# Gated pooling, convolution and memory attention with normalised residual output projection

A Trainium2 kernel in raw Bass for eight cores, and a series of changes to it. Each change is traced through the code, then its result is given.

The kernel normalises the input into `HT`, multiplies it by streamed weight chunks into the PSUM tiles `PZ` and `PS`, and combines the evacuated units with gates into `CCA`, `CCB` and `CCC`. The Pool queue refills six 4096-byte weight slots in the order that a recording pass wrote down, while ScalarE and VectorE do the gates, pooling, convolution, layer norm and softmax. The output projection walks 512-column blocks with weights in the twelve `WO` buffers, adds the residual from `XR`, and handles the last two blocks tile by tile with earlier columns read back into `YF`. Many tiles share SBUF bytes. `Sched` keeps the last writers and readers of every `Buf` together with its aliases, and places semaphore waits before each instruction.

## The inputs

The reference program's inputs, by name, type and shape, before any split over the cores:

~~~text
x_prompt: float32 [4, 2048, 4096]
mem_prompt: float32 [4, 256, 4096]
x_sample: float32 [128, 4, 4096]
cache_mem_k: float32 [1, 128, 256, 4, 256]
cache_mem_v: float32 [1, 128, 256, 4, 256]
state_pool: float32 [1, 128, 15, 1536]
state_conv: float32 [1, 128, 30, 1536]
norm_g: float32 [1, 4096]
mem_norm_g: float32 [1, 4096]
w_in: float32 [1, 4096, 9728]
w_mem_k: float32 [1, 4096, 1024]
w_mem_v: float32 [1, 4096, 1024]
w_pool: float32 [1, 4, 384, 384]
pool_scale: float32 [1, 1536]
w_dw: float32 [1, 31, 1536]
b_dw: float32 [1, 1536]
conv_ln_g: float32 [1, 1536]
conv_ln_b: float32 [1, 1536]
w_pw: float32 [1, 1536, 1536]
w_out: float32 [1, 4096, 4096]
final_norm_g: float32 [4096]
~~~

## The kernel

This version passes the check below. Parts that the changes do not touch are left out, as marked.

~~~python
import contextlib
import collections
import numpy as np
import concourse.bass as bass
import concourse.mybir as mybir
from concourse.bass_utils import run_bass_kernel_spmd
F32 = mybir.dt.float32
BF16 = mybir.dt.bfloat16
AF = mybir.ActivationFunctionType
ALU = mybir.AluOpType
AX = mybir.AxisListType
ENGS = ("pe", "act", "dve", "pool", "sp")
NCORES = 8
D = 4096
NPR = 1024
NH = 32
NS = 64
NT = NPR + NH + NS
W = NPR + NS
EPS = 1e-6
POOLW = (2, 4, 8, 16)
C_G, C_MG, C_PSC, C_BDW, C_LNG, C_LNB, C_WDW, C_INV, C_END = 0, 32, 64, 76, 88, 100, 112, 484, 548
U_U, U_GA, U_V, U_GG, U_GB, U_Q, U_GC = 0, 12, 24, 36, 48, 60, 68
NSLOT = 6
EUW = NH + NPR + 16 * 19
NBLK = 8
NLAST = 2
BASE = 16512
TOP = 229344
TRACE = False
class Buf:
    def __init__(self, name, spans=(), psum=False):
        self.name = name
        self.spans = list(spans)
        self.psum = psum
        self.w = []
        self.r = []
        self.dsem = None
        self.alias = []
class Sched:
    def __init__(self, nc, stack):
        self.nc = nc
        self.stack = stack
        self.h = {"pe": nc.tensor, "act": nc.scalar, "dve": nc.vector, "pool": nc.gpsimd, "sp": nc.sync}
        self.sems = {}
        self.cnt = {}
        self.known = {e: {} for e in ENGS}
        self.nsem = 0
        self.nbuf = 0
        self.bufs = []
        self.t = {e: 0.0 for e in ENGS}
    def buf(self, name, spans=(), psum=False):
        b = Buf(name, spans, psum)
        for o in self.bufs:
            if o.psum == psum and any(a < y and x < c for (a, c) in b.spans for (x, y) in o.spans):
                o.alias.append(b)
                b.alias.append(o)
        if b.spans:
            self.bufs.append(b)
        return b
    def _sem(self, key):
        if key not in self.sems:
            self.sems[key] = self.stack.enter_context(self.nc.semaphore("s%d" % self.nsem))
            self.nsem += 1
            self.cnt[key] = 0
        return self.sems[key]
    def _wait(self, eng, key, val):
        if self.known[eng].get(key, 0) >= val:
            return
        self.known[eng][key] = val
        self.h[eng].wait_ge(self.sems[key], val)
    def deps(self, eng, r, w):
        need = {}
        def add(ev):
            key, val, src = ev
            if src == eng and eng == "pe":
                return
            if val > need.get(key, 0):
                need[key] = val
# ... lines 80 to 94 left out
    def _mark(self, ev, r, w, wa):
        for b in r:
            b.r = [e for e in b.r if e[0] != ev[0]] + [ev]
        for b in w:
            b.w = [ev]
            b.r = []
        for b in wa:
            b.w = [e for e in b.w if e[0] != ev[0]] + [ev]
    def op(self, eng, fn, r=(), w=(), wa=(), t=0.0):
        self.deps(eng, r, tuple(w) + tuple(wa))
        key = ("eng", eng)
        sem = self._sem(key)
        self.cnt[key] += 1
        fn(self.h[eng]).then_inc(sem, 1)
        self._mark((key, self.cnt[key], eng), r, w, wa)
        self.t[eng] += t
    def dma(self, eng, fn, r=(), w=(), wa=(), sembuf=None):
        self.deps(eng, r, tuple(w) + tuple(wa))
        sb = sembuf or (w[0] if w else r[0])
        if sb.dsem is None:
            self.nbuf += 1
            sb.dsem = ("dma", sb.name, self.nbuf)
        sem = self._sem(sb.dsem)
        self.cnt[sb.dsem] += 16
        fn(self.h[eng]).then_inc(sem, 16)
        self._mark((sb.dsem, self.cnt[sb.dsem], "dma"), r, w, wa)
    def finish(self):
        for eng in ENGS:
            for key in list(self.cnt):
                if self.cnt[key] > 0:
                    self._wait(eng, key, self.cnt[key])
def build_program(loads_rec=None):
    nc = bass.Bass("TRN2", target_bir_lowering=False)
    def din(name, shape):
        return nc.dram_tensor(name, list(shape), F32, kind="ExternalInput").ap()
    def dout(name, shape):
        return nc.dram_tensor(name, list(shape), F32, kind="ExternalOutput").ap()
# ... lines 132 to 146 left out
    LD = {"in": w_in_d, "mk": w_mk_d, "mv": w_mv_d, "pw": w_pw_d, "ck": ck_d, "cv": cv_d}
# ... lines 148 to 154 left out
    with contextlib.ExitStack() as st:
        S = Sched(nc, st)
        ntile = [0]
        def raw(name, off, shape, dt):
            ntile[0] += 1
            n = 1
            for s_ in shape:
                n *= s_
            size = n * (4 if dt is F32 else 2)
            assert off % 32 == 0 and BASE + off + size <= TOP, (name, off, size, TOP - BASE)
            return nc.alloc_sbuf_tensor_at("%s_%d" % (name, ntile[0]), [128] + list(shape), dt, offset=BASE + off), size
        def at(name, off, shape, dt):
            t, size = raw(name, off, shape, dt)
            return t, S.buf(name, [(off, off + size)])
        HTS = 32 * NT * 2
        HT, _ = raw("HT", 0, [32, NT], BF16)
        HTb = [S.buf("HT%d" % i, [(kc * NT * 2 + i * 256, kc * NT * 2 + min(NT, i * 128 + 128) * 2) for kc in range(32)])
               for i in range(9)]
        o = HTS
        slot_o = o
        slots = [at("slot", o + 4096 * i, [2048], BF16) for i in range(NSLOT)]
        o += 4096 * NSLOT
        CS, CSb = at("CS", o, [C_END], F32)
        o += 2208
        IDB, IDb = at("IDB", o, [128], BF16)
        o += 256
        ONES, ONb = at("ONES", o, [128], BF16)
        o += 256
        NST, _ = raw("NST", o, [36], F32)
        NSTb = [S.buf("NST%d" % i) for i in range(11)]
        o += 160
        R = o
        R_SS = R + 26112
        R_YB = R + 34816
        R_AT = R + 73984
        R_Q = R + 87040
        R_EA = R + 99200
        R_HI = R + 107904
        R_LO = R + 110080
        R_END = R + 112000
        CCA = [at("CCA", R + 2176 * j, [W], BF16) for j in range(12)]
        SS, SSb = at("SS", R_SS, [W], F32)
        QS, _ = raw("QS", R_SS + 4352, [W], F32)
        QSb = [S.buf("QS%d" % h, [(R_SS + 4352 + 2176 * h, R_SS + 4352 + 2176 * h + 2176)]) for h in range(2)]
        YB = []
        YBb = []
        POS = [9, 10, 11, 3, 4, 5, 6, 7, 8, 0, 1, 2]
        def y_tile(j, p):
            oo = R_YB + 4352 * p
            return (raw("YB", oo, [W], F32)[0],
                    [S.buf("YB%d_0" % j, [(oo, oo + 2048)]), S.buf("YB%d_1" % j, [(oo + 2048, oo + 4096)]),
                     S.buf("YB%d_2" % j, [(oo + 4096, oo + 4352)])])
# ... lines 207 to 211 left out
        EU, _ = raw("EU", R_AT, [EUW], F32)
        EUp = S.buf("EUp", [(R_AT, R_AT + 4224)])
        EUs = S.buf("EUs", [(R_AT + 4224, R_AT + 5440)])
        TW = [at("TW", R_AT + 5440 * (1 + i), [EUW], F32) for i in range(2)]
        SGt, SGtb = at("SGt", R_AT + 5440 * 2, [W], F32)
        PL = [at("PL", R_AT + 16320 + 2176 * i, [W], BF16) for i in range(3)]
# ... lines 218 to 225 left out
        SGS = [at("SGS", R_END + 1024 + 256 * i, [NS], F32) for i in range(2)]
        HM, _ = raw("HM", R_YB + 5 * 4352, [32, 256], BF16)
        HMb = [S.buf("HM%d" % i, [(R_YB + 5 * 4352 + kc * 512 + i * 256, R_YB + 5 * 4352 + kc * 512 + i * 256 + 256)
                                  for kc in range(32)]) for i in range(2)]
        KST = [at("KST", R_END, [256], F32), at("KST", R_YB + 5 * 4352 + 16384, [256], F32)]
        XT = [at("XT", R, [D], F32), at("XT", R + 16384, [D], F32)]
        XN, XNb = [], []
        for i, oo in enumerate((R_YB + 4352, R_YB + 3 * 4352)):
            XN.append(raw("XN", oo, [D], BF16)[0])
            XNb.append([S.buf("XN%d_%d" % (i, h), [(oo + 4096 * h, oo + 4096 * h + 4096)]) for h in range(2)])
        IDF, IDFb = at("IDF", R_AT, [128], F32)
        q_off = [R_Q + 2176 * c for c in range(5)] + [R_HI, R_LO, R + 78336]
        QA, _ = raw("QA", q_off[0], [5, W], BF16)
        QB, _ = raw("QB", q_off[5], [2, W], BF16)
        QC, _ = raw("QC", q_off[7], [1, W], BF16)
        Qt = [QA[:, c, :] for c in range(5)] + [QB[:, 0, :], QB[:, 1, :], QC[:, 0, :]]
        Qb = [[S.buf("Q%d_%d" % (c, i), [(q_off[c] + 256 * i, q_off[c] + min(2176, 256 * i + 256))]) for i in range(9)] for c in range(8)]
        MU, MUb = at("MU", R_EA, [W], F32)
        RS, RSb = at("RS", R_EA + 4352, [W], F32)
        HI, HIb = at("HI", R_HI, [W], BF16)
        LO, LOb = at("LO", R_LO, [W], BF16)
        LNX = [at("LNX", R_SS + 2176 * POS[j], [W], BF16) for j in range(12)]
        CCB = [at("CCB", R + 52224 + 2176 * j, [W], BF16) for j in range(12)]
        c_off = [R + 80512] + q_off[0:7]
        CCC = [at("CCC", c_off[c], [W], BF16) for c in range(8)]
        SGB, SGBb = at("SGB", R + 82688, [W], F32)
        KT, KTb = at("KT", R_EA, [8, 256], BF16)
        PB, PBb = at("PB", R_EA + 4096, [4, 256], BF16)
        OS, OSb = at("OS", R_EA + 6144, [8, NS], F32)
        SM = [at("SM", R_EA + 8192 + 64 * i, [16], F32) for i in range(4)]
        PTS, PTSb = at("PTS", R + 97920, [8, NS], BF16)
        VB, VBb = at("VB", R_SS, [2, 1024], BF16)
        SGC = [at("SGC", R_SS + 4096 + 4352 * i, [W], F32) for i in range(2)]
        WO = [at("wo", R_SS + 16384, [8, 512], BF16)]
        WO += [at("wo", slot_o + 8192 * i, [8, 512], BF16) for i in range(3)]
        WO += [at("wo", 8192 * i, [8, 512], BF16) for i in (4, 5, 6, 7, 0, 1, 2, 3)]
        XR = [at("XR", R_EA + 2048 * i, [512], F32) for i in range(4)]
        YT = [at("YT", R + 82688 + 2048 * i, [512], F32) for i in range(2)]
        YT += [at("YT", 65536 + 2048 * i, [512], F32) for i in range(2)]
        JK, JKb = at("JK", 65536 + 4096, [512], BF16)
        SSQ, _ = raw("SSQ", 65536 + 5120, [9, 8], F32)
        SSQb = [S.buf("SSQ%d" % i, [(65536 + 5120 + 32 * i, 65536 + 5152 + 32 * i)]) for i in range(9)]
        SP2, SP2b = at("SP2", 65536 + 5568, [4], F32)
        R2, _ = raw("R2", 65536 + 5440, [32], F32)
        R2b = [S.buf("R2%d" % i, [(65536 + 5440, 65536 + 5568)]) if i == 0 else S.buf("R2%d" % i) for i in range(9)]
        YF = [at("YF", R_SS + 4096 * i, [1024], F32) for i in range(6)]
        FG, FGb = at("FG", slot_o, [D], F32)
        PZ = [st.enter_context(nc.psum_tensor("pz%d" % i, [128, 1024], F32)) for i in range(3)]
        PS = [st.enter_context(nc.psum_tensor("ps%d" % i, [128, 512], F32)) for i in range(2)]
        PZ16 = [t.bitcast(BF16) for t in PZ]
        PS16 = [t.bitcast(BF16) for t in PS]
        PZb = [S.buf("pz%d" % i, [(i * 4096, i * 4096 + 4096)], True) for i in range(3)]
        PSb = [S.buf("ps%d" % i, [(12288 + i * 2048, 14336 + i * 2048)], True) for i in range(2)]
        PO = [(PZ[i // 2][:, (i % 2) * 512:(i % 2) * 512 + 512], S.buf("po%d" % i, [(i * 2048, i * 2048 + 2048)], True))
              for i in range(6)]
        PO += [(PS[i][:, :], S.buf("po%d" % (6 + i), [(12288 + i * 2048, 14336 + i * 2048)], True)) for i in range(2)]
        rot = {"pz": 0, "ps": 0}
        def pz():
            i = rot["pz"] % 3
            rot["pz"] += 1
            return i
        def ps():
            i = rot["ps"] % 2
            rot["ps"] += 1
            return i
# ... lines 291 to 296 left out
        def w_fill():
            if recording:
                return
            while free_slots and wst["issue"] < len(loads):
                k = wst["issue"]
                wst["issue"] += 1
                name, i = loads[k]
                s = free_slots.popleft()
                load_slot[k] = s
                n = 1536 if name == "pw" else 2048
                S.dma("pool", lambda e: e.dma_start(out=slots[s][0][:, 0:n], in_=LD[name][i]), w=[slots[s][1]])
        def w_get(name, i):
            k = wst["get"]
            wst["get"] += 1
            if recording:
                rec.append((name, i))
                return k % NSLOT
            assert loads[k] == (name, i) and k in load_slot, (k, loads[k], name, i)
            return load_slot[k]
        def w_release(s):
            if recording:
                return
            free_slots.append(s)
            w_fill()
        def col(c):
            return CS[:, c:c + 1]
        def mm(out, lhsT, rhs, start, stop, r, w):
            n = 1
            for s_ in rhs.shape[1:]:
                n *= s_
            S.op("pe", lambda e: e.matmul(out, lhsT=lhsT, rhs=rhs, start=start, stop=stop), r=r, w=w, t=max(64, n) / 2400 + 0.0025)
        def sync_est(eng):
            S.t[eng] = max(S.t[eng], S.t["pe"])
        def act(out, in_, func, r, w, n, wa=(), **kw):
            S.op("act", lambda e: e.activation(out=out, in_=in_, func=func, **kw), r=r, w=w, wa=wa, t=n / 1200 + 0.25)
        def acopy(out, in_, r, w, n, wa=()):
            S.op("act", lambda e: e.copy(out=out, in_=in_), r=r, w=w, wa=wa, t=n / 1200 + 0.2)
        def tt(out, a, b, op, r, w, n, wa=()):
            S.op("dve", lambda e: e.tensor_tensor(out=out, in0=a, in1=b, op=op), r=r, w=w, wa=wa, t=n / 960 + 0.13)
        def ts(out, a, s1, s2, op0, op1, r, w, n, wa=()):
            if s2 is None:
                S.op("dve", lambda e: e.tensor_scalar(out=out, in0=a, scalar1=s1, scalar2=None, op0=op0), r=r, w=w, wa=wa, t=n / 960 + 0.13)
            else:
                S.op("dve", lambda e: e.tensor_scalar(out=out, in0=a, scalar1=s1, scalar2=s2, op0=op0, op1=op1), r=r, w=w, wa=wa,
                     t=n / 960 + 0.13)
        def stt(out, a, s, b, op0, op1, r, w, n, wa=()):
            S.op("dve", lambda e: e.scalar_tensor_tensor(out=out, in0=a, scalar=s, in1=b, op0=op0, op1=op1), r=r, w=w, wa=wa,
                 t=n / 960 + 0.13)
        bg = collections.deque()
        done = set()
        def bg_run(until):
            while bg and S.t["dve"] < until:
                try:
                    next(bg[0][1])
                except StopIteration:
                    done.add(bg[0][0])
                    bg.popleft()
        def bg_need(name):
            while bg and name not in done:
                try:
                    next(bg[0][1])
                except StopIteration:
                    done.add(bg[0][0])
                    bg.popleft()
        S.dma("sp", lambda e: e.dma_start(out=CS[:], in_=cs_d), w=[CSb])
        S.dma("sp", lambda e: e.dma_start(out=IDF[:], in_=id_d), w=[IDFb])
        S.op("dve", lambda e: e.tensor_copy(out=IDB[:], in_=IDF[:]), r=[IDFb], w=[IDb])
        S.op("dve", lambda e: e.memset(ONES[:], 1.0), w=[ONb])
        def norm_load(i, src, rows):
            b = i % 2
            S.dma("sp", lambda e: e.dma_start(out=XT[b][0][0:rows, :], in_=src), w=[XT[b][1]])
        def norm_scale(i, rows):
            b = i % 2
            xt, xtb, xn, xnb, nb = XT[b][0], XT[b][1], XN[b], XNb[b], NSTb[i]
            S.op("act", lambda e: e.activation(out=xn[0:rows, :], in_=xt[0:rows, :], func=AF.Square, accum_out=NST[0:rows, i:i + 1]),
                 r=[xtb], w=[xnb[0], xnb[1], nb])
            S.op("act", lambda e: e.activation(out=NST[0:rows, 12 + i:13 + i], in_=NST[0:rows, i:i + 1], func=AF.Sqrt, scale=1.0 / D, bias=EPS),
                 r=[nb], w=[nb])
            S.op("dve", lambda e: e.reciprocal(out=NST[0:rows, 24 + i:25 + i], in_=NST[0:rows, 12 + i:13 + i]), r=[nb], w=[nb])
# ... lines 376 to 379 left out
        def norm_transpose(i, rows, gcol, dst, dstb, c0, small):
            b = i % 2
            for q in range(4):
# ... lines 383 to 389 left out
                for k in range(8):
                    kc = q * 8 + k
                    S.op("pe", lambda e, k=k, kc=kc, tv=tv: e.transpose(out=tv[:, k, 0:rows], in_=XN[b][0:rows, kc * 128:(kc + 1) * 128],
                                                                        identity=IDB[0:rows, 0:rows]), r=[XNb[b][q // 2], IDb], w=[tb], t=0.06)
                S.op("dve", lambda e, q=q, tv=tv: e.tensor_tensor(
                    out=dst[:, q * 8:(q + 1) * 8, c0:c0 + rows], in0=tv[:, :, 0:rows],
                    in1=CS[:, gcol + q * 8:gcol + q * 8 + 8][:, :, None].broadcast_to([128, 8, rows]), op=ALU.mult),
                    r=[tb, CSb], wa=[dstb], t=1.2)
        SEGB = [HTb[0:4], HTb[4:8], HTb[8:9]]
        def seg_ops(sl, half, seg, lo, zi, si, rhsb):
            view = slots[sl][0][:, :].rearrange("p (k n) -> p k n", k=16)
            for k in range(16):
                kc = half * 16 + k
                for sg in seg:
                    if sg < 2:
                        out, a, b, tb = PZ[zi][:, sg * 512:(sg + 1) * 512], sg * 512, sg * 512 + 512, PZb[zi]
                    else:
                        out, a, b, tb = PS[si][:, 0:NT - lo], lo, NT, PSb[si]
                    mm(out, view[:, k, :], HT[:, kc, a:b], kc == 0, kc == 31, [slots[sl][1]] + SEGB[sg], [tb])
        def unit(idx, lo):
            zi, si = pz(), ps()
            for half in range(2):
                sl = w_get("in", 2 * idx + half)
                seg_ops(sl, half, (0, 1, 2), lo, zi, si, None)
                w_release(sl)
            bg_run(S.t["pe"] - 2.0)
            sync_est("dve")
            return zi, si
        def esa_load(j):
            S.dma("sp", lambda e: e.dma_start(out=ESA[:].rearrange("p s r -> p (s r)"), in_=scin_d[j]), w=[ESAb])
        def gg_evac(j, zi, si):
            b = j % 2
            if j >= 2:
                bg_need("conv%d" % (j - 2))
            act(EA[b][:, 0:NH], PS[si][:, 0:NH], AF.Sigmoid, [PSb[si]], [EAb[b][0]], NH)
            act(SGS[b][0][:], PS[si][:, NH:NH + NS], AF.Sigmoid, [PSb[si]], [SGS[b][1]], NS)
            act(EA[b][:, NH:NH + NPR], PZ[zi][:, :], AF.Sigmoid, [PZb[zi]], [], NPR, wa=[EAb[b][0]])
        def v_evac(j, zi, si):
            b = j % 2
            ea = EAb[b][0]
# ... lines 430 to 446 left out
        def sq_half(j, h):
            a, b = h * 544, h * 544 + 544
            act(SQ[:], YB[j][:, a:b], AF.Square, YBb[j], [SQb], 544)
        def sq_add(j, h):
            a, b = h * 544, h * 544 + 544
            if j == 0:
                S.op("dve", lambda e: e.tensor_copy(out=QS[:, a:b], in_=SQ[:]), r=[SQb], w=[QSb[h]], t=0.6)
            else:
                tt(QS[:, a:b], QS[:, a:b], SQ[:], ALU.add, [SQb, QSb[h]], [QSb[h]], 544)
        def conv_gen(j):
# ... lines 457 to 476 left out
            if j < 3:
                S.dma("sp", lambda e: e.dma_start(out=y_d[128 * j:128 * j + 128, 0:W], in_=YB[j][:]), r=YBb[j], w=[spb[j]])
            yield
        spb = [S.buf("sp%d" % j) for j in range(3)]
        def eus_load(j):
            S.dma("sp", lambda e: e.dma_start(out=EU[:, NH + NPR:], in_=spin_d[j]), w=[EUs])
        def u_evac(j, zi, si):
            g = j // 3
            wdt = POOLW[g]
            es = EU[:, NH + NPR:].rearrange("p (s r) -> p s r", s=16)
            acopy(EU[:, 0:NH], PS[si][:, 0:NH], [PSb[si]], [EUp], NH)
            acopy(es[:, :, 15:19], PS[si][:, NH:NH + NS].rearrange("p (s r) -> p s r", s=16), [PSb[si]], [], NS, wa=[EUs])
            acopy(EU[:, NH:NH + NPR], PZ[zi][:, :], [PZb[zi]], [], NPR, wa=[EUp])
            S.dma("sp", lambda e: e.dma_start(out=pss_d[j], in_=EU[:, NH + NPR:]), r=[EUs])
            S.dma("sp", lambda e: e.dma_start(out=psp_d[j], in_=EU[:, NH + NPR - 15:NH + NPR]), r=[EUp])
            sync_est("dve")
            S.t["dve"] += 1.0
            src, srcb = EU, [EUp, EUs]
            for l in range(1, g + 2):
                off = 1 << (l - 1)
                lo = (1 << l) - 1
                d_, db_ = TW[l % 2]
                tt(d_[:, lo:EUW], src[:, lo:EUW], src[:, lo - off:EUW - off], ALU.add, srcb, [db_], EUW)
                src, srcb = d_, [db_]
            pl, plb = PL[j % 3]
            stt(pl[:, 0:NPR], src[:, NH:NH + NPR], 1.0 / wdt, EU[:, NH:NH + NPR], ALU.mult, ALU.subtract, srcb + [EUp], [plb], NPR)
            ic = C_INV + g * 16
            tt(T16[:], src[:, NH:NH + 16], CS[:, ic:ic + 16], ALU.mult, srcb + [CSb], [T16b], 16)
            tt(pl[:, 0:16], T16[:], EU[:, NH:NH + 16], ALU.subtract, [T16b, EUp], [plb], 16)
            stt(pl[:, NPR:W].rearrange("p (s r) -> p s r", s=16), src[:, NH + NPR:].rearrange("p (s r) -> p s r", s=16)[:, :, 15:19],
                1.0 / wdt, es[:, :, 15:19], ALU.mult, ALU.subtract, srcb + [EUs], [plb], NS)
            if j < 11:
                eus_load(j + 1)
        def wp_load(g):
            S.dma("pool", lambda e: e.dma_start(out=WP[:].rearrange("p a b -> p (a b)"), in_=w_pool_d[g]), w=[WPb])
        def ga_evac(j, zi, si):
            act(SGt[:, NPR:W], PS[si][:, 0:NS], AF.Silu, [PSb[si]], [SGtb], NS)
            act(SGt[:, 0:NPR], PZ[zi][:, :], AF.Silu, [PZb[zi]], [], NPR, wa=[SGtb])
# ... lines 515 to 558 left out
        TILES = [(x_d[128 * i:min(NT, 128 * i + 128), :], min(NT - 128 * i, 128)) for i in range(9)]
        TILES += [(mem_d[0:128, :], 128), (mem_d[128:256, :], 128)]
        nload = [0]
        def stage_load():
            i = nload[0]
            nload[0] += 1
            if i < 11:
                norm_load(i, *TILES[i])
        def tile_T(i):
            norm_scale(i, TILES[i][1])
            stage_load()
            if i == 0 and not recording:
                S.deps("pool", [XT[0][1]], [])
                w_fill()
            if i < 9:
                norm_transpose(i, TILES[i][1], C_G, HT, HTb[i], 128 * i, True)
            else:
                norm_transpose(i, 128, C_MG, HM, HMb[i - 9], (i - 9) * 128, False)
# ... lines 577 to 583 left out
        fs = []
        def first_seg(u, seg, lo, zi, si):
            for half in range(2):
                seg_ops(fs[2 * u + half], half, (seg,), lo, zi, si, None)
# ... lines 588 to 622 left out
        def flush_mix():
            while pend:
                mix(pend.pop(0))
        def run_unit(kind, i):
            if TRACE:
                print("%8.1f dve %8.1f bg %d  %s %d" % (S.t["pe"], S.t["dve"], len(bg), kind, i))
            if kind == "u":
                flush_mix()
                u_evac(i, *unit(U_U + i, NPR))
            elif kind == "ga":
                z = unit(U_GA + i, NPR + NH)
                flush_mix()
                ga_evac(i, *z)
                pend.append(i)
            elif kind == "k":
                k_unit(i)
            elif kind == "v":
                v_unit(i)
            elif kind == "gg":
                gg_evac(i, *unit(U_GG + i, NPR))
                flush_mix()
            elif kind == "q":
                q_unit(i)
            elif kind == "vv":
                z = unit(U_V + i, NPR)
                flush_mix()
                v_evac(i, *z)
        def q_unit(c):
            zi, si = unit(U_Q + c, NPR + NH)
            acopy(Qt[c][:, NPR:W], PS[si][:, 0:NS], [PSb[si]], [Qb[c][8]], NS)
            acopy(Qt[c][:, 0:NPR], PZ[zi][:, :], [PZb[zi]], Qb[c][0:8], NPR)
        def pair(j):
            run_unit("gg", j)
            run_unit("vv", j)
        def idle(j):
            return j < 2 or "conv%d" % (j - 2) in done
        def stats():
            zz = []
            for src, sbs in ((SS, [SSb]), (QS, QSb)):
                z, s = pz(), ps()
                zz.append((z, s))
                acopy(HI[:], src[:], sbs, [HIb], W)
                tt(LO[:], src[:], HI[:], ALU.subtract, sbs + [HIb], [LOb], W)
                for part, pb in ((HI, HIb), (LO, LOb)):
                    for sg, (a, b) in enumerate(((0, 512), (512, 1024), (1024, W))):
                        out, tb = (PZ[z][:, a:b], PZb[z]) if sg < 2 else (PS[s][:, 0:NS], PSb[s])
                        mm(out, ONES[:], part[:, a:b], part is HI, part is LO, [ONb, pb], [tb])
            (z, s), (z2, s2) = zz
            ts(MU[:, NPR:W], PS[s][:, 0:NS], 1.0 / 1536, None, ALU.mult, None, [PSb[s]], [MUb], NS)
            ts(MU[:, 0:NPR], PZ[z][:, :], 1.0 / 1536, None, ALU.mult, None, [PZb[z]], [], NPR, wa=[MUb])
            tt(RS[:], MU[:], MU[:], ALU.mult, [MUb], [RSb], W)
            stt(RS[:, NPR:W], PS[s2][:, 0:NS], 1.0 / 1536, RS[:, NPR:W], ALU.mult, ALU.subtract, [PSb[s2], RSb], [RSb], NS)
            stt(RS[:, 0:NPR], PZ[z2][:, :], 1.0 / 1536, RS[:, 0:NPR], ALU.mult, ALU.subtract, [PZb[z2], RSb], [RSb], NPR)
        def ln_gen(js, first):
            if first:
                act(RS[:], RS[:], AF.Sqrt, [RSb], [RSb], W, scale=1.0, bias=EPS)
                S.op("dve", lambda e: e.reciprocal(out=RS[:], in_=RS[:]), r=[RSb], w=[RSb], t=7.0)
                yield
            for j in js:
                y, yb = YF3[j] if j < 3 else (YB[j], YBb[j])
                tt(y[:], y[:], MU[:], ALU.subtract, yb + [MUb], yb, W)
                tt(y[:], y[:], RS[:], ALU.mult, yb + [RSb], yb, W)
                act(LNX[j][0][:], y[:], AF.Silu, yb + [CSb], [LNX[j][1]], W, scale=col(C_LNG + j), bias=col(C_LNB + j))
                yield
# ... lines 687 to 692 left out
        while j < 12 or al or kl or ql:
            if ready is None and "conv11" in done:
                ready = S.t["dve"] + 8
            if ready is not None and S.t["pe"] >= ready:
# ... lines 697 to 699 left out
                if back:
                    bg.append(("ln1", ln_gen((0, 1, 2), False)))
            if j < 12 and idle(j) and not (j == 5 and kl):
                pair(j)
                j += 1
            elif kl:
                for _ in range(2):
                    if kl:
                        run_unit(*kl.popleft())
                if al:
                    run_unit(*al.popleft())
            elif al:
                run_unit(*al.popleft())
            else:
                if not back:
                    back = True
                    flush_mix()
                    for i in range(3):
                        S.dma("sp", lambda e, i=i: e.dma_start(out=YF3[i][0][:], in_=y_d[128 * i:128 * i + 128, 0:W]), r=[spb[i]], w=YF3[i][1])
                    if ready == 1e9:
                        bg.append(("ln1", ln_gen((0, 1, 2), False)))
# ... lines 721 to 729 left out
        def softmax(z, k):
            sm, smb = SM[k % 4]
            tv = PZ[z][:, :].rearrange("p (h n) -> p h n", h=4)
            S.op("dve", lambda e: e.tensor_reduce(out=sm[:, 0:4], in_=tv, axis=AX.X, op=ALU.max), r=[PZb[z]], w=[smb], t=1.2)
            ts(sm[:, 4:8], sm[:, 0:4], -1.0 / 16, None, ALU.mult, None, [smb], [smb], 4)
            for h in range(4):
                act(tv[:, h, :], tv[:, h, :], AF.Exp, [PZb[z], smb], [], 256, wa=[PZb[z], smb], scale=1.0 / 16, bias=sm[:, 4 + h:5 + h],
                    accum_out=sm[:, 8 + h:9 + h])
            S.op("dve", lambda e: e.reciprocal(out=sm[:, 12:16], in_=sm[:, 8:12]), r=[smb], w=[smb], t=0.1)
            tt(PB[:], tv, sm[:, 12:16][:, :, None].broadcast_to([128, 4, 256]), ALU.mult, [PZb[z], smb], [PBb], 1024)
        def p_transpose():
            z = pz()
            tv = PZ16[z][:, 0:1024].rearrange("p (k n) -> p k n", k=8)
            for h in range(4):
                for mc in range(2):
                    S.op("pe", lambda e, h=h, mc=mc: e.transpose(out=tv[:, 2 * h + mc, :], in_=PB[:, h, mc * 128:(mc + 1) * 128],
                                                                 identity=IDB[:]), r=[PBb, IDb], w=[PZb[z]], t=0.06)
            return tv, PZb[z]
        def qk_prompt(ti):
            z = pz()
            for h in range(4):
                for ec in range(2):
                    c = 2 * h + ec
                    mm(PZ[z][:, h * 256:(h + 1) * 256], Qt[c][:, ti * 128:(ti + 1) * 128], KT[:, c, :], ec == 0, ec == 1,
                       [Qb[c][ti], KTb], [PZb[z]])
            softmax(z, ti)
        def tr_prompt(ti):
            tv, tb = p_transpose()
            a, b = ti * 128, ti * 128 + 128
            acopy(QA[:, :, a:b], tv[:, 0:5, :], [tb], [Qb[c][ti] for c in range(5)], 640)
            acopy(QB[:, :, a:b], tv[:, 5:7, :], [tb], [Qb[c][ti] for c in (5, 6)], 256)
            acopy(QC[:, :, a:b], tv[:, 7:8, :], [tb], [Qb[7][ti]], 128)
        def qk_sample(q):
            z = pz()
            got = [w_get("ck", 4 * q + jj) for jj in range(4)]
            for h in range(4):
                for ec in range(2):
                    c = 2 * h + ec
                    for jj in range(4):
                        s_ = 4 * q + jj
                        w0 = NPR + (4 * s_ if s_ < 8 else 4 * s_ - 28)
                        view = slots[got[jj]][0][:, :].rearrange("p (c m) -> p c m", c=8)
                        mm(PZ[z][32 * jj:32 * jj + 32, h * 256:(h + 1) * 256], Qt[c][:, w0:w0 + 32], view[:, c, :], ec == 0, ec == 1,
                           [Qb[c][8], slots[got[jj]][1]], [PZb[z]])
            for sl in got:
                w_release(sl)
            softmax(z, 8 + q)
        def tr_sample(q):
            tv, tb = p_transpose()
            o_ = 0 if q < 2 else 28
            sv = tv.rearrange("p k (j r) -> p k j r", r=32)[:, :, :, o_:o_ + 4]
            dv = PTS[:, :, 16 * q:16 * q + 16].rearrange("p k (j t) -> p k j t", t=4)
            for k in range(8):
                acopy(dv[:, k], sv[:, k], [tb], [PTSb], 16)
        def pv_sample(q):
            z = pz()
            for jj in range(4):
                s_ = 4 * q + jj
                sl = w_get("cv", s_)
                view = slots[sl][0][:, :].rearrange("p (m e) -> p m e", m=2)
                for c in range(8):
                    for mc in range(2):
                        mm(PZ[z][:, c * 16 + 4 * jj:c * 16 + 4 * jj + 4], view[:, mc, c * 128:(c + 1) * 128],
                           PTS[:, 2 * (c // 2) + mc, 4 * s_:4 * s_ + 4], mc == 0, mc == 1, [slots[sl][1], PTSb], [PZb[z]])
                w_release(sl)
            acopy(OS[:, :, 16 * q:16 * q + 16], PZ[z][:, 0:128].rearrange("p (c t) -> p c t", c=8), [PZb[z]], [OSb], 128)
        steps = []
        for j in range(12):
            steps.append((qk_sample, tr_sample, j // 3) if j % 3 == 1 else (qk_prompt, tr_prompt, j - (j + 1) // 3))
        for j in range(12):
            zi, si = unit(U_GB + j, NPR + NH)
            act(SGB[:, NPR:W], PS[si][:, 0:NS], AF.Silu, [PSb[si]], [SGBb], NS)
            act(SGB[:, 0:NPR], PZ[zi][:, :], AF.Silu, [PZb[zi]], [], NPR, wa=[SGBb])
            if j > 0:
                steps[j - 1][1](steps[j - 1][2])
            sl = w_get("pw", j)
            view = slots[sl][0][:, 0:1536].rearrange("p (k n) -> p k n", k=12)
            z, s = pz(), ps()
            for kc in range(12):
                for sg, (a, b) in enumerate(((0, 512), (512, 1024), (1024, W))):
                    out, tb = (PZ[z][:, a:b], PZb[z]) if sg < 2 else (PS[s][:, 0:NS], PSb[s])
                    mm(out, view[:, kc, :], LNX[kc][0][:, a:b], kc == 0, kc == 11, [slots[sl][1], LNX[kc][1]], [tb])
            w_release(sl)
            tt(CCB[j][0][:, NPR:W], PS[s][:, 0:NS], SGB[:, NPR:W], ALU.mult, [PSb[s], SGBb], [CCB[j][1]], NS)
            tt(CCB[j][0][:, 0:NPR], PZ[z][:, :], SGB[:, 0:NPR], ALU.mult, [PZb[z], SGBb], [CCB[j][1]], NPR)
            if j in (3, 6, 9, 11):
                pv_sample((j - 1) // 3)
            steps[j][0](steps[j][2])
        S.dma("pool", lambda e: e.dma_start(out=VB[:], in_=mv_d.rearrange("(m q) c -> q m c", q=128)), r=[mvb], w=[VBb])
        wo_list = []
        wo_free = collections.deque(WO)
        def wo_load():
            k = len(wo_list)
            if k >= 32 or not wo_free:
                return
            t, tb = wo_free.popleft()
            wo_list.append((t, tb))
            S.dma("pool", lambda e: e.dma_start(out=t[:].rearrange("p k n -> p (k n)"), in_=w_out_d[k]), w=[tb])
        def wo_release(k):
            if k not in (1, 2) and (wo_list[k] is not WO[0] or len(wo_list) < 24):
                wo_free.append(wo_list[k])
                wo_load()
        def pv_prompt(c):
            b = c % 2
            h = c // 2
            z = pz()
            for mc in range(2):
                for sg in range(2):
                    mm(PZ[z][:, sg * 512:(sg + 1) * 512], VB[:, mc, c * 128:(c + 1) * 128], Qt[2 * h + mc][:, sg * 512:(sg + 1) * 512],
                       mc == 0, mc == 1, [VBb] + Qb[2 * h + mc][4 * sg:4 * sg + 4], [PZb[z]])
            tt(CCC[c][0][:, NPR:W], OS[:, c, :], SGC[b][0][:, NPR:W], ALU.mult, [OSb, SGC[b][1]], [CCC[c][1]], NS)
            tt(CCC[c][0][:, 0:NPR], PZ[z][:, :], SGC[b][0][:, 0:NPR], ALU.mult, [PZb[z], SGC[b][1]], [CCC[c][1]], NPR)
        for c in range(8):
            b = c % 2
            zi, si = unit(U_GC + c, NPR + NH)
            act(SGC[b][0][:, NPR:W], PS[si][:, 0:NS], AF.Silu, [PSb[si]], [SGC[b][1]], NS)
            act(SGC[b][0][:, 0:NPR], PZ[zi][:, :], AF.Silu, [PZb[zi]], [], NPR, wa=[SGC[b][1]])
            if c == 0:
                steps[11][1](steps[11][2])
                continue
            for c_ in ((0, 1) if c == 1 else (c,)):
                pv_prompt(c_)
            if c == 6:
# ... lines 853 to 855 left out
        CC = CCA + CCB + CCC
        OT = [(128 * i, 128 * i, 128) for i in range(8)] + [(NPR, NPR + NH, NS)]
        ydb = [S.buf("y%d" % i) for i in range(9)]
        order = []
        for blk in range(NBLK - NLAST):
            if blk % 2:
                order.append((blk, 9))
            order += [(blk, ti) for ti in range(8)]
        order += [(blk, ti) for ti in range(9) for blk in range(NBLK - NLAST, NBLK)]
        nxr = [0]
        def xr_load():
            n = nxr[0]
            if n >= len(order):
                return
            nxr[0] += 1
            blk, ti = order[n]
            if ti == 9:
                for h in range(2):
                    S.dma("sp", lambda e, h=h: e.dma_start(out=XR[n % 4][0][64 * h:64 * h + 64, :],
                                                           in_=x_d[NPR + NH:NT, (blk - 1 + h) * 512:(blk + h) * 512]),
                          w=[XR[n % 4][1]] if h == 0 else [], wa=[XR[n % 4][1]] if h else [], sembuf=XR[n % 4][1])
                return
            t0, x0, rows = OT[ti]
            S.dma("sp", lambda e: e.dma_start(out=XR[n % 4][0][0:rows, :], in_=x_d[x0:x0 + rows, blk * 512:(blk + 1) * 512]), w=[XR[n % 4][1]])
        for _ in range(3):
            xr_load()
        nyf = [0]
        def yf_load():
            m = nyf[0]
            if m >= 27:
                return
            nyf[0] += 1
            ti, p = m // 3, m % 3
            t0, x0, rows = OT[ti]
            S.dma("sp", lambda e: e.dma_start(out=YF[m % 6][0][0:rows, :], in_=y_d[t0:t0 + rows, p * 1024:(p + 1) * 1024]),
                  r=[ydb[ti]], w=[YF[m % 6][1]])
        def pair_tile(n, blk, o_, ob):
            for q in range(4):
                for k in range(8):
                    kc = 8 * q + k
                    for h in range(2):
                        t, tb = wo_list[4 * (blk - 1 + h) + q]
                        mm(o_[64 * h:64 * h + 64, :], CC[kc][0][:, NPR:W], t[:, k, :], kc == 0, kc == 31, [tb, CC[kc][1]], [ob])
                wo_release(4 * (blk - 1) + q)
            yt, yb = YT[n % 4]
            tt(yt[:], o_, XR[n % 4][0][:], ALU.add, [ob, XR[n % 4][1]], [yb], 512)
            c = blk // 2
            S.op("act", lambda e: e.activation(out=JK[:], in_=yt[:], func=AF.Square, accum_out=SP2[:, c:c + 1]), r=[yb], w=[JKb], wa=[SP2b])
            for h in range(2):
                S.dma("sp", lambda e, h=h: e.dma_start(out=y_d[NPR:W, (blk - 1 + h) * 512:(blk + h) * 512], in_=yt[64 * h:64 * h + 64, :]),
                      r=[yb], wa=[ydb[8]], sembuf=yb)
            if blk == NBLK - NLAST - 1:
                for h in range(2):
                    S.dma("sp", lambda e, h=h: e.dma_start(out=SSQ[0:64, 8, 3 * h:3 * h + 3], in_=SP2[64 * h:64 * h + 64, 0:3]),
                          r=[SP2b], w=[], wa=[SSQb[8]], sembuf=SSQb[8])
        for n, (blk, ti) in enumerate(order):
            if blk == 1 and ti == 0:
                S.dma("sp", lambda e: e.dma_start(out=FG[:], in_=fg_d), w=[FGb])
            xr_load()
            if blk == NBLK - NLAST and ti == 0:
                for _ in range(6):
                    yf_load()
            o_, ob = PO[n % 8]
            if ti == 9:
                pair_tile(n, blk, o_, ob)
                continue
            t0, x0, rows = OT[ti]
            last = blk >= NBLK - NLAST
            for q in range(4):
                t, tb = wo_list[4 * blk + q]
                for k in range(8):
                    kc = 8 * q + k
                    mm(o_[0:rows, :], CC[kc][0][:, t0:t0 + rows], t[:, k, :], kc == 0, kc == 31, [tb, CC[kc][1]], [ob])
                if not last and ti == 7 and blk % 2:
                    wo_release(4 * blk + q)
            yt, yb = YT[n % 4]
            tt(yt[0:rows, :], o_[0:rows, :], XR[n % 4][0][0:rows, :], ALU.add, [ob, XR[n % 4][1]], [yb], 512)
            S.op("act", lambda e: e.activation(out=JK[0:rows, :], in_=yt[0:rows, :], func=AF.Square, accum_out=SSQ[0:rows, ti, blk:blk + 1]),
                 r=[yb], w=[JKb], wa=[SSQb[ti]])
            if not last:
                S.dma("sp", lambda e: e.dma_start(out=y_d[t0:t0 + rows, blk * 512:(blk + 1) * 512], in_=yt[0:rows, :]),
                      r=[yb], wa=[ydb[ti]], sembuf=yb)
            elif blk < NBLK - 1:
                for p in range(3):
                    f, fb = YF[(3 * ti + p) % 6]
                    tt(f[0:rows, :], f[0:rows, :], FG[0:rows, p * 1024:(p + 1) * 1024], ALU.mult, [fb, FGb], [fb], 1024)
                tt(yt[0:rows, :], yt[0:rows, :], FG[0:rows, 3072:3584], ALU.mult, [yb, FGb], [yb], 512)
            else:
# ... lines 944 to 949 left out
                rs = R2[0:rows, 20 + ti:21 + ti]
                def put(src, sb_, c0, c1):
                    S.dma("sp", lambda e: e.dma_start(out=y_d[t0:t0 + rows, c0:c1], in_=src[0:rows, 0:c1 - c0]), r=[sb_], sembuf=sb_)
                pieces = [YF[(3 * ti + p) % 6] for p in range(3)]
# ... lines 954 to 969 left out
def _host_inputs(inp):
# ... lines 971 to 979 left out
    sc[:, :, 0:30] = f(inp["state_conv"])[0].transpose(0, 2, 1)
    def tiled(w, kk, n):
        k, c = w.shape
        v = w.reshape(k // 128 // kk, kk, 128, c // n, n).transpose(3, 0, 2, 1, 4)
        return np.ascontiguousarray(v).reshape(-1, 128, kk * n)
# ... lines 985 to 1021 left out
_NC_CACHE = {}
def kernel(**inputs):
# ... lines 1024 to 1029 left out
    R = res.results
# ... lines 1031 to 1054 left out
~~~

## The check

Each version is built for the chip and then run in the instruction-level simulator with its race detector on. The run must end, and the outputs must be finite and agree with the reference within bounds. A version can fail by a data race (a PSUM bank conflict among them), a semaphore race, a deadlock, NaN or inf, wrong values, a read of memory that it has not written, or a refusal by the build. The simulator fills memory that was never written with NaN and refuses most reads of bytes that still belong to an earlier tile.

## Change 1, to the kernel above

This one passes the check and is taken as given; a later change starts from it.

~~~diff
--- before.py
+++ after.py
@@ -265,7 +265,6 @@
         JK, JKb = at("JK", 65536 + 4096, [512], BF16)
         SSQ, _ = raw("SSQ", 65536 + 5120, [9, 8], F32)
         SSQb = [S.buf("SSQ%d" % i, [(65536 + 5120 + 32 * i, 65536 + 5152 + 32 * i)]) for i in range(9)]
-        SP2, SP2b = at("SP2", 65536 + 5568, [4], F32)
         R2, _ = raw("R2", 65536 + 5440, [32], F32)
         R2b = [S.buf("R2%d" % i, [(65536 + 5440, 65536 + 5568)]) if i == 0 else S.buf("R2%d" % i) for i in range(9)]
         YF = [at("YF", R_SS + 4096 * i, [1024], F32) for i in range(6)]
@@ -761,17 +760,16 @@
             acopy(QC[:, :, a:b], tv[:, 7:8, :], [tb], [Qb[7][ti]], 128)
         def qk_sample(q):
             z = pz()
-            got = [w_get("ck", 4 * q + jj) for jj in range(4)]
-            for h in range(4):
-                for ec in range(2):
-                    c = 2 * h + ec
-                    for jj in range(4):
-                        s_ = 4 * q + jj
-                        w0 = NPR + (4 * s_ if s_ < 8 else 4 * s_ - 28)
-                        view = slots[got[jj]][0][:, :].rearrange("p (c m) -> p c m", c=8)
+            for jj in range(4):
+                s_ = 4 * q + jj
+                w0 = NPR + (4 * s_ if s_ < 8 else 4 * s_ - 28)
+                sl = w_get("ck", s_)
+                view = slots[sl][0][:, :].rearrange("p (c m) -> p c m", c=8)
+                for h in range(4):
+                    for ec in range(2):
+                        c = 2 * h + ec
                         mm(PZ[z][32 * jj:32 * jj + 32, h * 256:(h + 1) * 256], Qt[c][:, w0:w0 + 32], view[:, c, :], ec == 0, ec == 1,
-                           [Qb[c][8], slots[got[jj]][1]], [PZb[z]])
-            for sl in got:
+                           [Qb[c][8], slots[sl][1]], [PZb[z]])
                 w_release(sl)
             softmax(z, 8 + q)
         def tr_sample(q):
@@ -793,9 +791,7 @@
                            PTS[:, 2 * (c // 2) + mc, 4 * s_:4 * s_ + 4], mc == 0, mc == 1, [slots[sl][1], PTSb], [PZb[z]])
                 w_release(sl)
             acopy(OS[:, :, 16 * q:16 * q + 16], PZ[z][:, 0:128].rearrange("p (c t) -> p c t", c=8), [PZb[z]], [OSb], 128)
-        steps = []
-        for j in range(12):
-            steps.append((qk_sample, tr_sample, j // 3) if j % 3 == 1 else (qk_prompt, tr_prompt, j - (j + 1) // 3))
+        steps = [(qk_sample, tr_sample, q) for q in range(4)] + [(qk_prompt, tr_prompt, ti) for ti in range(8)]
         for j in range(12):
             zi, si = unit(U_GB + j, NPR + NH)
             act(SGB[:, NPR:W], PS[si][:, 0:NS], AF.Silu, [PSb[si]], [SGBb], NS)
@@ -812,8 +808,8 @@
             w_release(sl)
             tt(CCB[j][0][:, NPR:W], PS[s][:, 0:NS], SGB[:, NPR:W], ALU.mult, [PSb[s], SGBb], [CCB[j][1]], NS)
             tt(CCB[j][0][:, 0:NPR], PZ[z][:, :], SGB[:, 0:NPR], ALU.mult, [PZb[z], SGBb], [CCB[j][1]], NPR)
-            if j in (3, 6, 9, 11):
-                pv_sample((j - 1) // 3)
+            if 4 <= j < 8:
+                pv_sample(j - 4)
             steps[j][0](steps[j][2])
         S.dma("pool", lambda e: e.dma_start(out=VB[:], in_=mv_d.rearrange("(m q) c -> q m c", q=128)), r=[mvb], w=[VBb])
         wo_list = []
@@ -826,7 +822,7 @@
             wo_list.append((t, tb))
             S.dma("pool", lambda e: e.dma_start(out=t[:].rearrange("p k n -> p (k n)"), in_=w_out_d[k]), w=[tb])
         def wo_release(k):
-            if k not in (1, 2) and (wo_list[k] is not WO[0] or len(wo_list) < 24):
+            if k not in (1, 2) and (wo_list[k] is not WO[0] or len(wo_list) < 20):
                 wo_free.append(wo_list[k])
                 wo_load()
         def pv_prompt(c):
@@ -856,11 +852,7 @@
         CC = CCA + CCB + CCC
         OT = [(128 * i, 128 * i, 128) for i in range(8)] + [(NPR, NPR + NH, NS)]
         ydb = [S.buf("y%d" % i) for i in range(9)]
-        order = []
-        for blk in range(NBLK - NLAST):
-            if blk % 2:
-                order.append((blk, 9))
-            order += [(blk, ti) for ti in range(8)]
+        order = [(blk, ti) for blk in range(NBLK - NLAST) for ti in range(9)]
         order += [(blk, ti) for ti in range(9) for blk in range(NBLK - NLAST, NBLK)]
         nxr = [0]
         def xr_load():
@@ -889,44 +881,22 @@
             t0, x0, rows = OT[ti]
             S.dma("sp", lambda e: e.dma_start(out=YF[m % 6][0][0:rows, :], in_=y_d[t0:t0 + rows, p * 1024:(p + 1) * 1024]),
                   r=[ydb[ti]], w=[YF[m % 6][1]])
-        def pair_tile(n, blk, o_, ob):
-            for q in range(4):
-                for k in range(8):
-                    kc = 8 * q + k
-                    for h in range(2):
-                        t, tb = wo_list[4 * (blk - 1 + h) + q]
-                        mm(o_[64 * h:64 * h + 64, :], CC[kc][0][:, NPR:W], t[:, k, :], kc == 0, kc == 31, [tb, CC[kc][1]], [ob])
-                wo_release(4 * (blk - 1) + q)
-            yt, yb = YT[n % 4]
-            tt(yt[:], o_, XR[n % 4][0][:], ALU.add, [ob, XR[n % 4][1]], [yb], 512)
-            c = blk // 2
-            S.op("act", lambda e: e.activation(out=JK[:], in_=yt[:], func=AF.Square, accum_out=SP2[:, c:c + 1]), r=[yb], w=[JKb], wa=[SP2b])
-            for h in range(2):
-                S.dma("sp", lambda e, h=h: e.dma_start(out=y_d[NPR:W, (blk - 1 + h) * 512:(blk + h) * 512], in_=yt[64 * h:64 * h + 64, :]),
-                      r=[yb], wa=[ydb[8]], sembuf=yb)
-            if blk == NBLK - NLAST - 1:
-                for h in range(2):
-                    S.dma("sp", lambda e, h=h: e.dma_start(out=SSQ[0:64, 8, 3 * h:3 * h + 3], in_=SP2[64 * h:64 * h + 64, 0:3]),
-                          r=[SP2b], w=[], wa=[SSQb[8]], sembuf=SSQb[8])
         for n, (blk, ti) in enumerate(order):
+            t0, x0, rows = OT[ti]
+            last = blk >= NBLK - NLAST
             if blk == 1 and ti == 0:
                 S.dma("sp", lambda e: e.dma_start(out=FG[:], in_=fg_d), w=[FGb])
             xr_load()
-            if blk == NBLK - NLAST and ti == 0:
+            if n == (NBLK - NLAST) * 9:
                 for _ in range(6):
                     yf_load()
             o_, ob = PO[n % 8]
-            if ti == 9:
-                pair_tile(n, blk, o_, ob)
-                continue
-            t0, x0, rows = OT[ti]
-            last = blk >= NBLK - NLAST
             for q in range(4):
                 t, tb = wo_list[4 * blk + q]
                 for k in range(8):
                     kc = 8 * q + k
                     mm(o_[0:rows, :], CC[kc][0][:, t0:t0 + rows], t[:, k, :], kc == 0, kc == 31, [tb, CC[kc][1]], [ob])
-                if not last and ti == 7 and blk % 2:
+                if not last and ti == 8:
                     wo_release(4 * blk + q)
             yt, yb = YT[n % 4]
             tt(yt[0:rows, :], o_[0:rows, :], XR[n % 4][0][0:rows, :], ALU.add, [ob, XR[n % 4][1]], [yb], 512)
~~~

## Change 2, to the kernel above

~~~diff
--- before.py
+++ after.py
@@ -912,7 +912,7 @@
             if blk == 1 and ti == 0:
                 S.dma("sp", lambda e: e.dma_start(out=FG[:], in_=fg_d), w=[FGb])
             xr_load()
-            if blk == NBLK - NLAST and ti == 0:
+            if n == (NBLK - NLAST) * 9:
                 for _ in range(6):
                     yf_load()
             o_, ob = PO[n % 8]
~~~

The change ties the first six `yf_load` calls to the position `n == (NBLK - NLAST) * 9` in `order` instead of to the first tile of the last blocks. Two things are to be checked: whether the `YF` loads are issued before the first `tt` that multiplies them by `FG`, and whether no matmul issued after those loads still needs weights in the `WO[0]` bytes that `YF` shares.

In this kernel blocks 0, 2 and 4 put 8 entries each into `order`, and blocks 1, 3 and 5 put 9, because of `order.append((blk, 9))`. That makes 51 entries before the last blocks, so `n = 51` is `(6, 0)`, 52 is `(7, 0)`, 53 is `(6, 1)` and 54 is `(7, 1)`. The condition `n == (NBLK - NLAST) * 9` is true at 54.

At `n = 51` the branch `elif blk < NBLK - 1` multiplies `YF[0]`, `YF[1]` and `YF[2]` by `FG`. The six loads are still three entries away. `YF[0]` starts at `R_SS` and is 4096 bytes long, the same bytes as `VB`, which the DMA from `mv_d` filled. The first `tt` therefore reads bytes that still belong to `VB`, and takes bf16 memory values for fp32 output columns. This place breaks, and a chip would compute wrong rows as well.

The second place holds. `WO[0]` serves loads 0, 12 and 22; load 22 is in block 5, whose matmuls end at `n = 50`, and blocks 6 and 7 use loads 24 to 31.

Verdict: it reads memory that it has not written, or goes out of bounds.

Result: the version read memory that it had not written, or went out of bounds.

~~~text
RuntimeError: Attempt to read data for sbuf tensor YF_139_181 (id: 144) accessed memory that's potentially conflicting with
  - VB_112_154 (line 165, 
~~~

## Change 3, on top of change 1

This one passes the check and is taken as given; a later change starts from it.

~~~diff
--- before.py
+++ after.py
@@ -861,12 +861,6 @@
                 return
             nxr[0] += 1
             blk, ti = order[n]
-            if ti == 9:
-                for h in range(2):
-                    S.dma("sp", lambda e, h=h: e.dma_start(out=XR[n % 4][0][64 * h:64 * h + 64, :],
-                                                           in_=x_d[NPR + NH:NT, (blk - 1 + h) * 512:(blk + h) * 512]),
-                          w=[XR[n % 4][1]] if h == 0 else [], wa=[XR[n % 4][1]] if h else [], sembuf=XR[n % 4][1])
-                return
             t0, x0, rows = OT[ti]
             S.dma("sp", lambda e: e.dma_start(out=XR[n % 4][0][0:rows, :], in_=x_d[x0:x0 + rows, blk * 512:(blk + 1) * 512]), w=[XR[n % 4][1]])
         for _ in range(3):
~~~

## Change 4, on top of change 3

~~~diff
--- before.py
+++ after.py
@@ -265,6 +265,7 @@
         JK, JKb = at("JK", 65536 + 4096, [512], BF16)
         SSQ, _ = raw("SSQ", 65536 + 5120, [9, 8], F32)
         SSQb = [S.buf("SSQ%d" % i, [(65536 + 5120 + 32 * i, 65536 + 5152 + 32 * i)]) for i in range(9)]
+        SP2, SP2b = at("SP2", 65536 + 5568, [4], F32)
         R2, _ = raw("R2", 65536 + 5440, [32], F32)
         R2b = [S.buf("R2%d" % i, [(65536 + 5440, 65536 + 5568)]) if i == 0 else S.buf("R2%d" % i) for i in range(9)]
         YF = [at("YF", R_SS + 4096 * i, [1024], F32) for i in range(6)]
@@ -360,7 +361,6 @@
         S.dma("sp", lambda e: e.dma_start(out=CS[:], in_=cs_d), w=[CSb])
         S.dma("sp", lambda e: e.dma_start(out=IDF[:], in_=id_d), w=[IDFb])
         S.op("dve", lambda e: e.tensor_copy(out=IDB[:], in_=IDF[:]), r=[IDFb], w=[IDb])
-        S.op("dve", lambda e: e.memset(ONES[:], 1.0), w=[ONb])
         def norm_load(i, src, rows):
             b = i % 2
             S.dma("sp", lambda e: e.dma_start(out=XT[b][0][0:rows, :], in_=src), w=[XT[b][1]])
@@ -399,7 +399,11 @@
             view = slots[sl][0][:, :].rearrange("p (k n) -> p k n", k=16)
             for k in range(16):
                 kc = half * 16 + k
-                for sg in seg:
+                todo = [(sg, k) for sg in seg]
+                if seg == (0, 1, 2) and kc < 12:
+                    todo = [(0, k), (1, k)] if kc < 6 else [(0, k), (2, k - 6), (1, k), (2, k)]
+                for sg, kk in todo:
+                    kc = half * 16 + kk
                     if sg < 2:
                         out, a, b, tb = PZ[zi][:, sg * 512:(sg + 1) * 512], sg * 512, sg * 512 + 512, PZb[zi]
                     else:
~~~

The change declares `SP2` again, removes the memset of `ONES`, and reorders the matmuls of `seg_ops` so that segment 2 of the first chunks is issued later. Two things are to be checked: whether `ONES` holds 1.0 when the matmuls of `stats` read it, and whether each matmul in `seg_ops` pairs its `HT[:, kc, a:b]` with the weight slice of the same chunk.

`ONES` has 256 bytes of its own between `IDB` and `NST`. The slot area with `FG` and `WO[1]` to `WO[3]` ends at the start of `CS`, and everything from `R` upward begins after `NST`. The deleted line, `memset(ONES[:], 1.0)` with `w=[ONb]`, was the fill of these bytes. `stats` still issues `mm(out, ONES[:], part[:, a:b], ...)` with `ONb` among its reads. With no write event on `ONb` there is nothing to wait for, and the first of these matmuls loads `ONES` as its stationary operand from memory never written. The place breaks there; on a chip the means and variances would come from leftover bytes.

The second place is also faulty. `kc` now follows `kk`, but the matmul keeps `view[:, k, :]`. In half 0, for `k` from 6 to 11, the entry `(2, k - 6)` multiplies chunks 0 to 5 of `HT` by the weights of chunks 6 to 11. Those operands are all written, so this only yields wrong sums for the final comparison; the read of `ONES` stops the version earlier. The declaration of `SP2` emits no instruction.

Verdict: it reads memory that it has not written, or goes out of bounds.

Result: the version read memory that it had not written, or went out of bounds.

~~~text
RuntimeError: Attempt to read data for sbuf tensor ONES_10_52 (id: 15) accessed memory that's uninitialized
~~~

## Change 5, to the kernel above

~~~diff
--- before.py
+++ after.py
@@ -793,9 +793,7 @@
                            PTS[:, 2 * (c // 2) + mc, 4 * s_:4 * s_ + 4], mc == 0, mc == 1, [slots[sl][1], PTSb], [PZb[z]])
                 w_release(sl)
             acopy(OS[:, :, 16 * q:16 * q + 16], PZ[z][:, 0:128].rearrange("p (c t) -> p c t", c=8), [PZb[z]], [OSb], 128)
-        steps = []
-        for j in range(12):
-            steps.append((qk_sample, tr_sample, j // 3) if j % 3 == 1 else (qk_prompt, tr_prompt, j - (j + 1) // 3))
+        steps = [(qk_sample, tr_sample, q) for q in range(4)] + [(qk_prompt, tr_prompt, ti) for ti in range(8)]
         for j in range(12):
             zi, si = unit(U_GB + j, NPR + NH)
             act(SGB[:, NPR:W], PS[si][:, 0:NS], AF.Silu, [PSb[si]], [SGBb], NS)
~~~

The change reorders `steps` so that the four sample attention steps run first and the eight prompt steps follow, leaving the `pv_sample` calls at their old iterations. Two things are to be checked: whether `tr_sample(q)` has written its part of `PTS` before each `pv_sample(q)` reads it, and whether the four `ck` slots that `qk_sample` holds together are all in `load_slot` at each `w_get`.

Iteration `j` calls `steps[j - 1][1]` after its unit, then possibly `pv_sample`, then `steps[j][0]`. With the samples first, `tr_sample(q)` runs at `j = q + 1`, that is at 1, 2, 3 and 4. `pv_sample((j - 1) // 3)` still runs at 3, 6, 9 and 11 for `q` = 0, 1, 2 and 3. Each `q` is therefore transposed before its use. `tr_sample(q)` writes `PTS` columns `16 * q` to `16 * q + 16`, and `pv_sample(q)` reads `4 * s_` with `s_ = 4 * q + jj`, the same sixteen columns. Both name `PTSb`, so the matmuls wait for the copies.

`NSLOT` is 6, and `w_fill` issues the next entries of `loads` whenever a slot is free. Before `qk_sample` starts, the two `in` slots, the `pw` slot and any `cv` slots of the iteration have gone through `w_release`. Four `ck` entries held together fit in six slots, so `k in load_slot` is true at each `w_get`. The recording pass walks the same `steps`, so `loads[k]` has the new order too. `tr_prompt` writes only columns below `NPR`, leaving the sample queries intact.

Verdict: it passes the check.

Result: the version passed the check.
